# A change to a kernel

A Trainium2 kernel in raw Bass. Each change is traced through the code before it is run; then its result is given, and at the end why.

## The inputs

From the reference program:

~~~python
D_MODEL = 1024
BATCH = 1
SEQ = 256
DEPTH = 4
GRID_W = 64
CTX_LEN = 256
N_MIXERS = 3
EPS = 1e-6
NEG_INF = -1e30
ROPE_BASE = 10000.0
ADA_STD = 0.02
A_HEADS = 16
A_KV_HEADS = 4
A_HEAD_DIM = 64
A_WINDOW = 128
A_BLOCK = 128
A_WIDTH = A_HEADS * A_HEAD_DIM
A_KV_WIDTH = A_KV_HEADS * A_HEAD_DIM
A_IN = 2 * A_WIDTH + 2 * A_KV_WIDTH
B_HEADS = 8
B_NOPE = 128
B_ROPE = 64
B_VDIM = 128
B_Q_RANK = 256
B_KV_RANK = 128
B_BLOCK = 128
B_WIDTH = B_HEADS * B_VDIM
B_IN = B_Q_RANK + B_KV_RANK + B_ROPE + B_WIDTH
C_HEADS = 4
C_QK_DIM = 128
C_V_DIM = 256
C_QK_WIDTH = C_HEADS * C_QK_DIM
C_WIDTH = C_HEADS * C_V_DIM
C_CONV = 5
C_CHUNK = 128
C_IN = 2 * C_QK_WIDTH + 3 * C_WIDTH + 4 * C_HEADS
F_BIAS = 3.0
DEPTH_2 = 1
HEAD_DIM = 64
NSA_HEADS = 8
NSA_KV_GROUPS = 2
SWA_HEADS = 8
SWA_KV_GROUPS = 2
FOX_HEADS = 8
MIX_WIDTH = 8 * HEAD_DIM
N_BRANCH = 3
Q_BLOCK = 128
CMP_LEN = 32
CMP_STRIDE = 16
CMP_HIDDEN = 256
SLC_LEN = 64
SLC_TOPK = 8
NSA_WINDOW = 256
SWA_WINDOW = 128
def setup_inputs(seed=0):
    out = dict(first_inputs(seed))
    for name, value in second_inputs(seed + 1).items():
        if name != "x":
            out[name + "_2"] = value
    return out
def setup_inputs(seed=0):
    import zlib
    import numpy as np
    out = dict(_drawn_inputs(seed))
    spreads = {}
    factors = {'l0_sink': 8.0,
     'l1_g_qa': 3.462,
     'l3_sink': 8.0,
     'norm_mix_2': 3.319,
     'qk_gain_2': 5.247,
     'cmp_pos_2': 4.487,
     'sinks_2': 22.164,
     'conv_b_2': 6.197,
     'norm_ffn_2': 4.503}
    for name, (base, spread) in spreads.items():
        noise = np.random.default_rng([zlib.crc32(name.encode()), seed]).standard_normal(out[name].shape)
        drawn = base * np.exp(spread * noise) if base else spread * noise
        out[name] = jnp.asarray(drawn.astype(out[name].dtype))
    for name, factor in factors.items():
        out[name] = (out[name] * factor).astype(out[name].dtype)
    return out
~~~

## The kernel

This version passes the check below. Parts that the changes do not touch are left out, as marked.

~~~python
from contextlib import ExitStack
import numpy as np
import concourse.bass as bass
from concourse import mybir
F32 = mybir.dt.float32
ALU = mybir.AluOpType
ACT = mybir.ActivationFunctionType
AX_X = mybir.AxisListType.X
P = 128
D = 1024
DC = D // P
SEQ = 256
LT = SEQ // P
TILES = 2 * LT
HALF = 512
STRIP = 32
# ... lines 17 to 27 left out
A_HEADS, A_DIM = 16, 64
B_HEADS, B_NOPE, B_ROPE, B_V = 8, 128, 64, 128
B_QR, B_KVR = 256, 128
C_HEADS, C_QK, C_V, C_TAPS = 4, 128, 256, 5
# ... lines 32 to 36 left out
DOWN_PAIRS = [list(range(2 * _i, min(2 * _i + 2, FFC // 2))) for _i in range(DOWN_BLOCKS)]
# ... lines 38 to 45 left out
EARLY = 4
# ... lines 47 to 52 left out
LOWEST = -3.0e38
KINDS = ("window", "latent", "mlstm", "window")
# ... lines 55 to 62 stand in the diff
                     31: (0, 6, 8), 33: (1, 6, 8)},
                 1: {12: (0, 0, 2), 13: (0, 2, 4), 14: (1, 0, 2), 15: (1, 2, 4), 16: (0, 4, 8), 17: (1, 4, 6), 18: (1, 6, 8)},
                 2: {16: (0, 0, 2), 17: (0, 2, 3), 18: (0, 3, 4)},
                 3: {14: (0, 0, 3), 15: (0, 3, 6), 16: (1, 0, 3), 17: (1, 3, 6), 18: (0, 6, 8)}}
def weight_blocks():
    blocks = []
    blocks += [(f"0 {n}", BLOCK) for n in ("ada 2", "kv", "ada 3", "ada 0", "ada 1")]
    for layer, kind in enumerate(KINDS):
        if kind == "window":
            names = ("q0", "ada 4", "q1", "ada 5", "z0") if layer == 0 else ("q0", "q1", "kv", "z0")
            blocks += [(f"{layer} {n}", BLOCK) for n in names]
            blocks += [(f"{layer + (what == 'ada')} {what}{'' if what == 'z' else ' '}{i}", BLOCK) for what, i in BESIDE_BLOCKS[layer]]
# ... lines 75 to 94 left out
BLOCKS = weight_blocks()
BLOCK_AT = {name: i for i, (name, _) in enumerate(BLOCKS)}
# ... lines 97 to 132 left out
def group_stages():
    va = lambda n: ("va" * n)[:n]
    out = []
    for layer, kind in enumerate(KINDS):
        last = layer == len(KINDS) - 1
# ... lines 138 to 159 left out
        else:
            out += [(f"{layer} v", "a")] + last_turn + [(f"{layer} v", "a"), last_gate, (f"{layer} v", "aa")]
            out += [(f"{layer} gate logits", "v"), (f"{layer} gates", "v"), (f"{layer} quads", "vv"), gate, (f"{layer} quads", "vvv"), (f"{layer} cum", "v"), (f"{layer} z", "v"), (f"{layer} gT", "v"),
                    (f"{layer} z", "v" * 7)]
        if kind == "latent":
            out += [(stage, "v") for stage in beside_stages(layer)]
# ... lines 166 to 171 stand in the diff
            out += [(f"{layer} y1", "v")]
            if t:
# ... lines 174 to 178 left out
    owners = {"cum": "v", "hid": "a", "cumT": "v", "hidT": "a", "cmp begin": "v", "cmpT": "v", "sc": "v", "pT": "va", "m": "a", "br": "v"}
    for name, k, _ in branch_items():
        if name == "cmp" or (name in ("m", "sc") and k[1]):
            continue
        stage = "s branch" if name == "br" else "s cmp" if name == "cmp begin" else f"s {name}"
# ... lines 184 to 190 left out
for _stage, _owners in group_stages():
    STAGES.setdefault(_stage, []).extend(range(len(OWNERS), len(OWNERS) + len(_owners)))
    GROUP_STAGE += [_stage] * len(_owners)
    OWNERS += _owners
BESIDE_STAGES = [_n for _l in BESIDE for _n in beside_stages(_l)] + ["s m"]
# ... lines 196 to 202 stand in the diff
        BANK_OF.append(_last)
        BEFORE.append(None)
        continue
    if _stage.endswith(" late") and _stage != "0 late" or _g == STAGES["2 y0"][0]:
        BANK_OF.append(LATE_BANK)
        BEFORE.append(STAGES["2 y0"][0] if _stage == "3 late" else None)
        continue
# ... lines 210 to 216 stand in the diff
    BEFORE.append(_holder.get(_last))
    _holder[_last] = _g
# ... lines 219 to 223 left out
SLOT_OF = [Z_CHUNKS.index(c) for c in range(DC)]
# ... lines 225 to 239 left out
def build(nc, dram, out):
    with ExitStack() as ctx:
        def sbuf(name, shape):
            return ctx.enter_context(nc.sbuf_tensor(name, shape, F32))
        sems = {}
        def flag(name):
            if name not in sems:
                sems[name] = ctx.enter_context(nc.semaphore(name.replace(" ", "_")))
            return sems[name]
        ring = sbuf("ring", [P, RING, BLOCK])
        arena = sbuf("arena", [P, 8 * 4096])
        consts = sbuf("consts_sb", [P, 6 * P + 2 * SEQ])
        strip_sum = sbuf("strip_sum", [P, STRIP])
        masks = sbuf("masks_sb", [P, 4, HALF])
        vec = sbuf("vec", [P, N_VECTORS])
        gate_rows = sbuf("gate_rows", [P, 2, D])
        gate_turned = sbuf("gate_turned", [DC, 2, P])
        probs = sbuf("probs", [P, ROWS, HALF + 4])
        probs_t = sbuf("probs_t", [P, 2, HALF])
        key_bias = sbuf("key_bias", [P, 4])
        cond = sbuf("cond_sb", [P, DC, 2])
# ... lines 261 to 267 stand in the diff
        rstd = sbuf("rstd", [P, 80])
        power = sbuf("power", [P, 80])
        gates = sbuf("gates_sb", [P, TILES, 16])
        logf = sbuf("logf", [P, TILES, 8])
        gsum = sbuf("gsum", [P, TILES, 8])
        negf = sbuf("negf", [P, TILES, 8])
        table = sbuf("table_sb", [BUCKETS, 16])
        half_gain = sbuf("half_gain", [P, 16])
        region = lambda i, n=1: arena[:, 4096 * i:4096 * (i + n)]
        X, XN, HT, QT, KT, V, Z, R = (region(i) for i in range(8))
        tokens = lambda r, n=TILES: r[:, :n * D].rearrange("p (t d) -> p t d", t=n)
        feats = lambda r, w=HALF: r.rearrange("p (c t) -> p c t", t=w)
        x, xn, o, v, z = tokens(X), tokens(XN), tokens(XN), tokens(V), tokens(Z)
        y = v
        hT, qT, kT = feats(HT), feats(QT), feats(KT)
# ... lines 283 to 285 left out
        rows_of = {0: row_pairs(R), 1: row_pairs(XN), 3: row_pairs(R)}
        turned_of = {0: turned_pairs(KT[:, 2 * HALF:]), 1: turned_pairs(HT), 3: turned_pairs(KT[:, 2 * HALF:])}
        down = V[:, 0:4 * 384].rearrange("p (t n) -> p t n", t=TILES)
        rankT = XN[:, 0:3 * HALF].rearrange("p (c t) -> p c t", c=3)
# ... lines 290 to 295 left out
        token_sums = {layer: [quarter(r[:, 1024 * i:1024 * i + 1024]) for i in range(4)] for layer, r in ((0, Z), (1, QT), (2, R))}
        thirds = lambda r: [quarter(r[:, 1024 * i:1024 * i + 1024]) for i in range(3)]
# ... lines 298 to 303 stand in the diff
        grow = feats(R)
        gT, far_rows, far = probs_t[0:8, 0, :], probs_t[0:8, 1, 64:128].rearrange("p (a t) -> p a t", t=8), probs_t[:, 1, 0:64].rearrange("p (k t) -> p k t", k=8)
        near = XN.rearrange("p (u n) -> p u n", n=P)
        decay_rows = [[probs[:, 0, 0:HALF], probs[:, 1, 0:HALF]], [probs[:, 2, 0:HALF], probs_t[:, 0, :]], [HT[:, 0:HALF], HT[:, HALF:2 * HALF]]]
        decay_turned = HT[:, 2 * HALF:4 * HALF].rearrange("p (s n) -> p s n", s=2)
        oT = feats(R)
        neg_top, floor = logf, gsum
        shift_strip = probs_t[:, 1, 0:DC * STRIP].rearrange("p (k n) -> p k n", k=DC)
        gate_logits, small_logits = probs_t[0:16, 1, :], probs_t[:, 1, 0:SEQ]
        hT2 = HT[:, 0:2048].rearrange("p (c t) -> p c t", c=DC)
# ... lines 314 to 316 left out
        squares = [(X[:, 2048:4096], XN[:, 3200:3584]), (HT[:, 2048:4096], XN[:, 3584:3968])]
# ... lines 318 to 353 left out
        ident, turn, ones, upto, since = (cst(i) for i in range(5))
# ... lines 355 to 368 left out
        made, saved_v, saved_a = flag("made"), flag("saved_by_vector"), flag("saved_by_scalar")
# ... lines 370 to 392 left out
        for layer in (0, 1, 3):
# ... lines 394 to 471 left out
        for layer, kind in enumerate(KINDS):
# ... lines 473 to 491 left out
        for layer in (0, 1, 3):
# ... lines 493 to 504 left out
        def modulation_group(layer, which):
            return STAGES[f"{layer} {which}"][0]
# ... lines 507 to 510 left out
        def ring_block(name):
            i = BLOCK_AT[name]
            return ring[:, SLOT_AT[i], :], weights_in[SLOT_AT[i]], 16 * LOADS_IN_SLOT[i]
# ... lines 514 to 534 left out
        z_before, y_before, total, tanhs_before = {}, {}, 0, 0
        for layer in range(len(KINDS)):
# ... lines 537 to 554 left out
        def small_weights(b):
            return ring_block(f"s {SMALL[b]}")[0].rearrange("p (k n) -> p k n", k=DC)
        tokens_of = lambda t, j: hT2[:, 4 * j:4 * j + 4, rows(t)]
        small_token_sums = [XN[:, HALF * i:HALF * (i + 1)].rearrange("p (k n) -> p k n", n=P) for i in range(4)]
# ... lines 559 to 569 left out
            return [(mergedT[:, 4 * (i % 2):4 * (i % 2) + 4, rows(i // 2)], ps[:, :].rearrange("p (c t) -> p c t", c=4), 0.5, None)]
        def down_block(i):
# ... lines 572 to 578 stand in the diff
            def begin(g):
                assert g == groups_begun[0], (g, groups_begun, GROUP_STAGE[g])
                groups_begun[0] += 1
                return free_bank(g)
# ... lines 583 to 590 left out
            def weights(name):
                block_, arrived, value = ring_block(name)
                pe.wait_ge(arrived, value)
                return block_
            def project(g, pairs, out=None, stop_inc=True):
                ps = begin(g)
# ... lines 597 to 599 left out
                return last.then_inc(made, 1)
            def weights_done(name):
                block_free_at[BLOCK_AT[name]] = (made, groups_begun[0])
            def turn_group(g, sources):
# ... lines 604 to 609 left out
                last.then_inc(made, 1)
# ... lines 611 to 621 left out
            def half_modulation(half):
                g, w = modulation_group(0, f"scale{half}"), ring_block("0 ada 2")[0]
                pe.wait_ge(*((flag("first_half_in"), 16) if half == 0 else ring_block("0 ada 2")[1:]))
# ... lines 625 to 628 left out
            def half_turn(half):
                pe.wait_ge(saved_v, V_UPTO[modulation_group(0, f"scale{half}") + 1])
                ps = begin(modulation_group(0, f"scale{half} turn"))
                for j in range(2):
                    last = mm(ps[:, 2 * j:2 * j + 2], mod_row[:, rows(j)], strip_sum[:, 0:2], start=True, stop=True)
                last.then_inc(made, 1)
            def modulation_products(layer, i):
                which, blocks = modulation_of(layer, i)
                g, slot = modulation_group(layer, which), 2 * (EARLY - 1 - blocks.index(i))
                if i == blocks[0]:
                    free_bank(g)
                if i == blocks[-1]:
                    begin(g)
                w = weights(f"{layer} ada {i}")
                for k in range(DC):
                    strip = slice(STRIP * (k % 4), STRIP * (k % 4 + 1))
                    last = mm(bank[BANK_OF[g]][strip, :], cond_strip[:, k, slot:slot + STRIP], w[:, k * HALF:(k + 1) * HALF],
                              start=(i == blocks[0] and k < 4), stop=(i == blocks[-1] and k >= 4), tile_position=(0, strip.start))
                if i == blocks[-1]:
                    last.then_inc(made, 1)
                    weights_done(f"{layer} ada {i}")
                else:
# ... lines 651 to 656 stand in the diff
                for k in range(DC):
                    strip = slice(STRIP * (k % 4), STRIP * (k % 4 + 1))
                    last = mm(ps[strip, :], cond_strip[:, k, 2 * EARLY - 4:2 * EARLY - 4 + STRIP], w[:, k * HALF:(k + 1) * HALF],
                              start=(k < 4), stop=False, tile_position=(0, strip.start))
                last.then_inc(modulation_made, 1)
                modulations.append((layer, 5))
                block_free_at[BLOCK_AT[f"{layer} ada 5"]] = (modulation_made, len(modulations))
                pe.wait_ge(flag("unit_ready"), 1)
                pe.wait_ge(flag("late_sums_ready"), layer)
# ... lines 666 to 672 stand in the diff
                g, n = modulation_group(layer, turn_name(which)), 2 * len(MODULATION[layer][which])
                pe.wait_ge(saved_v, V_UPTO[modulation_group(layer, which) + 1])
                ps = begin(g)
                for j in range(4):
                    last = mm(ps[:, n * j:n * j + n], mod_row[:, rows(j)], strip_sum[:, 0:n], start=True, stop=True)
                last.then_inc(made, 1)
            def beside_step(layer, i):
# ... lines 680 to 686 left out
                if i in turns:
                    modulation_turn(layer + 1, "early")
                if layer in FIRST_OUTPUTS and i in FIRST_OUTPUTS[layer]:
                    first_outputs(layer, *FIRST_OUTPUTS[layer][i])
            def first_outputs(layer, t, a, b):
# ... lines 692 to 701 left out
                for slot in range(a, b):
                    if layer != 2:
                        done = 2 * t + slot // 4 if layer == 1 else slot // 2 * tiles + t
                        pe.wait_ge(w_saved, first_pair[layer] // 2 + done + 1)
# ... lines 706 to 708 left out
                if b == DC:
                    last.then_inc(made, 1)
            def z_products(layer, tiles, i, chunks):
# ... lines 712 to 719 left out
                if chunks[-1] == DC - 1:
                    last.then_inc(made, 1)
                    if i % 4 == 3:
                        weights_done(f"{layer} z{Z_CHUNKS[i] // 4}")
            def merge_products(j, chunks):
# ... lines 725 to 731 left out
                if chunks[-1] == DC - 1:
                    last.then_inc(made, 1)
                    if j % 2:
                        weights_done(f"s m{j // 2}")
            def strips(g, pairs, n):
                ps = begin(g)
                for k, (a, b) in enumerate(pairs):
                    strip = slice(STRIP * (k % 4), STRIP * (k % 4 + 1))
                    last = mm(ps[strip, 0:n], a, b, start=(k < 4), stop=(k >= len(pairs) - 4), tile_position=(0, strip.start))
                last.then_inc(made, 1)
            def cumulated():
# ... lines 743 to 746 left out
                mm(ps[:, 8:16], upto, logf[:, 1, :], start=False, stop=True).then_inc(made, 1)
            def cumulated_turn():
# ... lines 749 to 753 left out
                last.then_inc(made, 1)
# ... lines 755 to 759 left out
            def hidden_turn(w):
# ... lines 761 to 764 left out
                last.then_inc(made, 1)
            def compressed():
# ... lines 767 to 775 left out
                last.then_inc(made, 1)
                weights_done("s cmp_w2")
            def compressed_scores(part):
# ... lines 779 to 791 left out
                if part == SC_PARTS - 1:
                    last.then_inc(made, 1)
# ... lines 794 to 902 left out
            def attend_window(layer):
# ... lines 904 to 934 left out
                def outputs(k):
# ... lines 936 to 951 left out
                    for e in range(2):
                        value = slice(A_DIM * (q["kv"] + e), A_DIM * (q["kv"] + e + 1))
# ... lines 954 to 1019 left out
            def seven_products(layer, b, at_product=None, between=None):
# ... lines 1021 to 1059 left out
                product(6, part_of(hT, 1, 1), t4).then_inc(made, 1)
                weights_done(f"{layer} {QUADS[layer][b]}")
            def output_projection(layer, tiles):
                groups, src = y_groups(layer), oT if KINDS[layer] == "mlstm" else qT
                chunk = lambda k: SLOT_OF[k] if KINDS[layer] == "window" else k
                for half in range(2):
                    w = weights(f"{layer} out{half}")
                    for t in range(tiles):
# ... lines 1068 to 1075 left out
                        if half == 0 and t < (1 if KINDS[layer] == "mlstm" else 2):
                            done = max(b for g, _, b in FIRST_OUTPUTS[layer].values() if g == t)
                            if done < DC:
                                first_outputs(layer, t, done, DC)
# ... lines 1080 to 1085 stand in the diff
                    if layer < 3 and half:
                        late_modulation(layer + 1)
            def first_turn(c, tiles):
                ps = bank[BANK_OF[STAGES["0 hT"][c]]]
                for t in tiles:
                    last = nc.tensor.transpose(ps[:, rows(t)], xn[:, t, rows(c)], ident)
                return last
            def last_turns(chunks):
                for c in chunks:
                    begin(STAGES["0 hT"][c])
                    first_turn(c, (TILES - 1,)).then_inc(made, 1)
            def key_products(c, chunks):
                g, w = STAGES["0 qkv"][c], ring_block("0 kv")[0]
# ... lines 1099 to 1107 left out
                if chunks[-1] == DC - 1:
                    last.then_inc(made, 1)
# ... lines 1110 to 1113 left out
            def key_bias_turn():
# ... lines 1115 to 1118 left out
                last.then_inc(made, 1)
            def value_products(chunks):
                w = weights("0 kv")
                for k in chunks:
                    pe.wait_ge(flag("shifted_by_scalar") if k % 2 else flag("shifted_by_vector"), k // 2 + 1)
                    for t in range(TILES):
# ... lines 1125 to 1131 left out
                        if k == DC - 1:
                            last.then_inc(made, 1)
# ... lines 1134 to 1172 left out
            for layer, kind in enumerate(KINDS):
# ... lines 1174 to 1233 left out
                else:
# ... lines 1235 to 1257 left out
                    last.then_inc(made, 1)
# ... lines 1259 to 1272 left out
            def small_products(b, which):
# ... lines 1274 to 1276 left out
                for i in which:
# ... lines 1278 to 1299 left out
                    last.then_inc(made if i == 6 else small_made, 1)
# ... lines 1301 to 1320 left out
            last.then_inc(made, 1)
# ... lines 1322 to 1367 left out
            for f, g in enumerate(groups):
                gated_products(f, begin(g), rows(1) if f < 2 else slice(0, SEQ)).then_inc(made, 1)
# ... lines 1370 to 1409 left out
        def _(dve):
            vec_op = nc.vector
            steps = flag("vector_step")
            taken = [0]
            def step(ins):
                taken[0] += 1
                return ins.then_inc(steps, 1)
            def settle():
                dve.wait_ge(steps, taken[0])
            def wait_made(g):
                dve.wait_ge(made, g + 1)
# ... lines 1421 to 1434 left out
            def save_modulation(layer, which):
                ps = wait_made(modulation_group(layer, which))
                half = {"scale0": 0, "scale1": 1}.get(which[:6])
                if half is not None and "turn" in which:
                    at = slice(8 + 2 * half, 10 + 2 * half)
                    vec_op.tensor_tensor(mod[:, at, :], ps[:, 0:4].rearrange("p (j r) -> p j r", r=2),
                                         vcol("0 b_ada")[:, at].unsqueeze(2).broadcast_to([P, 2, 2]), ALU.add).then_inc(saved_v, 1)
                elif "turn" not in which:
                    n = HALF if half is None else SEQ
                    vec_op.tensor_copy(mod_row[:, 0:n], ps[:, 0:n]).then_inc(saved_v, 1)
                else:
                    blocks = MODULATION[layer]["early" if which == "turn" else which[:-5]]
                    at, n = slice(4 * blocks[0], 4 * blocks[-1] + 4), len(blocks)
                    vec_op.tensor_tensor(mod[:, at, :].rearrange("p (i j) r -> p i j r", j=4),
                                         ps[:, 0:8 * n].rearrange("p (j i r) -> p i j r", i=n, r=2),
                                         vcol(f"{layer} b_ada")[:, at].rearrange("p (i j) -> p i j", j=4).unsqueeze(3)
                                         .broadcast_to([P, n, 4, 2]), ALU.add).then_inc(saved_v, 1)
# ... lines 1452 to 1458 left out
            def scale_columns(layer):
                dve.wait_ge(saved_v, V_UPTO[modulation_group(layer, "turn") + 1])
                vec_op.scalar_tensor_tensor(mod[:, 8:16, :], mod[:, 8:16, :], 1.0,
                                            vcol(f"{layer} g_pre").unsqueeze(2).broadcast_to([P, 8, 2]), ALU.add, ALU.mult)\
                    .then_inc(flag("mod_ready"), 1)
                dve.wait_ge(flag("mod_ready"), layer)
            def first_scale(part):
                dve.wait_ge(saved_v, V_UPTO[modulation_group(0, f"scale{part} turn") + 1])
# ... lines 1467 to 1471 left out
            def add_shift():
                dve.wait_ge(saved_v, V_UPTO[modulation_group(0, "shift turn") + 1])
# ... lines 1474 to 1482 left out
            def scale_gates(layer):
                dve.wait_ge(saved_v, V_UPTO[modulation_group(layer, "late turn") + 1])
# ... lines 1485 to 1492 left out
            def normalise(root, t):
                dve.wait_ge(flag("roots_done"), root_at[f"{root} {t}"])
                vec_op.tensor_scalar(xn[:, t, :], x[:, t, :], rstd[:, t:t + 1], None, ALU.mult).then_inc(flag("normed"), 1)
# ... lines 1496 to 1527 left out
            def attend_window(layer):
# ... lines 1529 to 1548 left out
                def save_output(k):
                    q = pairs[2 * k]
                    dve.wait_ge(w_out, k0 + k + 1)
                    if layer == 1:
                        heads = slice(q["h"], q["h"] + 4)
# ... lines 1554 to 1556 left out
                    vec_op.tensor_tensor(
                        qT[:, 2 * q["q"]:2 * q["q"] + 2, rows(q["t"])],
                        o_bank[(k0 + k) % 2][:, 0:2 * P].rearrange("p (c t) -> p c t", c=2),
# ... lines 1560 to 1565 stand in the diff
                        rotate(8 + i, 9 + i)
                    if 1 <= i <= n:
# ... lines 1568 to 1639 left out
            def save_branch(i):
                (m, half, t), g = branch_of[i], STAGES["s branch"][i]
                cols = slice(HALF * half, HALF * (half + 1))
# ... lines 1643 to 1646 left out
                vec_op.scalar_tensor_tensor(dst, merge[m][t][:, cols], 1.0, ps[:, :], ALU.add, ALU.mult).then_inc(saved_v, 1)
# ... lines 1648 to 1715 left out
            def finish_log_forget(rows_of, target, value):
                dve.wait_ge(flag("softplus"), value)
                dve.wait_ge(flag("forget_ready"), value)
# ... lines 1719 to 1731 left out
            def combine(layer, b, between):
                at, g, scale = FIRST_QUAD[layer] + b, STAGES[f"{layer} quads"][b], QUAD_SCALE[layer]
                first, total, other = pair_of(first_part), pair_of(part_sum), pair_of(other_sum)
# ... lines 1735 to 1745 left out
                add(total, 2, first, 0).then_inc(parts_v, 1)
                between("second")
                dve.wait_ge(parts_made, 6 * at + 4)
                add(other, 3, total, 2).then_inc(parts_v, 1)
                between("third")
                dve.wait_ge(parts_made, 6 * at + 5)
                add(total, 4, total, 3).then_inc(parts_v, 1)
                add(target(1, 1), 3, total, 4).then_inc(parts_v, 1)
# ... lines 1754 to 1757 left out
                dve.wait_ge(made, g + 1)
                add(target(1, 0), 6, total, 4).then_inc(saved_v, 1)
                between("last")
            def mlstm(layer):
# ... lines 1762 to 1869 left out
                def products(i):
# ... lines 1871 to 1873 left out
                    for d in range(2):
                        row, cols = decay_rows[i % 3][d], q["used"][d]
# ... lines 1876 to 1878 left out
                def reciprocals(i):
                    q, s = decay[i], 2 * i % SLOTS
                    sums, out = stat[:, 2, s:s + 2], stat[:, 3, s:s + 2]
# ... lines 1882 to 1887 left out
                def both_directions(i):
                    q, s = decay[i], 2 * i % SLOTS
                    d = 1 - q["base"]
                    base, other, cols = decay_rows[i % 3][q["base"]], decay_rows[i % 3][d], q["used"][d]
# ... lines 1892 to 1894 left out
                def save_output(i):
                    q = decay[i]
                    cols = slice(C_V * q["h"], C_V * (q["h"] + 1))
# ... lines 1898 to 1900 left out
                def normalise_head(j):
                    t, h = j // C_HEADS, j % C_HEADS
                    dve.wait_ge(flag("roots_done"), root_at[f"{layer} head {j}"])
                    cols = slice(C_V * h, C_V * (h + 1))
                    vec_op.scalar_tensor_tensor(o[:, t, cols], o[:, t, cols], rstd[:, 16 + 4 * t + h:17 + 4 * t + h],
                                                z[:, t, cols], ALU.mult, ALU.mult).then_inc(flag("heads_normed"), 1)
# ... lines 1907 to 1923 left out
                                     half_gain[:, 0:4].unsqueeze(2).broadcast_to([P, 4, P]), ALU.mult).then_inc(saved_v, 1)
            def halves(region_, tiles):
# ... lines 1926 to 1948 stand in the diff
                    half, t = i // tiles, i % tiles
                    ps = wait_made(groups[i])
                    dve.wait_ge(flag("y_squared"), y_before[layer] + i + 1)
                    cols = slice(HALF * half, HALF * (half + 1))
                    vec_op.tensor_tensor(y[:, t, cols], ps[:, :], gate_rows[:, t // LT, cols], ALU.mult).then_inc(saved_v, 1)
                dve.wait_ge(flag("gate_rows_in"), 16 * (layer + 1))
                for t in range(tiles):
# ... lines 1956 to 1961 stand in the diff
                    gated(tiles + t)
                    if layer == 3 and t:
# ... lines 1964 to 1970 left out
                    if layer < 3 and t == tiles - 1:
                        save_modulation(layer + 1, "late")
# ... lines 1973 to 1975 left out
            settle()
            dve.wait_ge(flag("strip_cleared"), 1)
            vec_op.tensor_scalar(cond_strip[:, :, 2 * EARLY - 2:2 * EARLY], cond[:, :, :], 0.5, None, ALU.mult).then_inc(flag("cond_ready"), 1)
# ... lines 1979 to 1989 left out
            for layer, kind in enumerate(KINDS):
# ... lines 1991 to 2040 left out
                elif kind == "latent":
# ... lines 2042 to 2081 left out
                    wait_saved(dve, f"{layer} v")
                    dve.wait_ge(flag("z_gated"), 8)
# ... lines 2084 to 2090 stand in the diff
            vec_op.tensor_tensor(rev, ps[0:16, 0:384], rev_mask, ALU.add).then_inc(saved_v, 1)
            save("s p", second_inputs, range(0, 1))
# ... lines 2093 to 2115 left out
            def combine_small(b, between):
# ... lines 2117 to 2144 left out
                dve.wait_ge(made, STAGES["s small quads"][b] + 1)
# ... lines 2146 to 2197 left out
            for i, g in enumerate(groups_of("s out")):
                t, half = i // 2, i % 2
                cols = slice(HALF * half, HALF * (half + 1))
                ps = wait_made(g)
                vec_op.tensor_tensor(x[:, t, cols], x[:, t, cols], ps[:, :], ALU.add).then_inc(saved_v, 1)
# ... lines 2203 to 2210 left out
            def subtract_down(i):
                n, w = len(DOWN_PAIRS[i]), down_block(i)
                t1, t2, t4 = (r[:, 0:n, :] for r in down_sums[i % 2])
                _, arrived, value = ring_block(f"s down{i}")
                dve.wait_ge(arrived, value)
# ... lines 2216 to 2271 left out
        def _(sc):
            act_op = nc.scalar.activation
            def wait_made(g):
                sc.wait_ge(made, g + 1)
# ... lines 2276 to 2287 left out
            def square_x(t):
                act_op(xn[:, t, :], x[:, t, :], ACT.Square, accum_out=sq[:, t:t + 1]).then_inc(flag("squares_made"), 1)
# ... lines 2290 to 2297 left out
            def add_shift():
                sc.wait_ge(saved_v, V_UPTO[modulation_group(0, "shift turn") + 1])
# ... lines 2300 to 2384 left out
            def square_compressed():
                wait_saved(sc, "s cmp")
                act_op(hid[0:30, 0, 0:DIM2], kc, ACT.Square, accum_out=sq[0:30, 76:77]).then_inc(flag("kc_squared"), 1)
# ... lines 2388 to 2405 left out
            def softplus(target, logits, value):
                sc.wait_ge(flag("forget_ready"), value)
                at = flag("softplus_step")
                act_op(target, logits, ACT.Abs).then_inc(at, 1)
                sc.wait_ge(at, 2 * value - 1)
                act_op(target, target, ACT.Exp, scale=-1.0).then_inc(at, 1)
                sc.wait_ge(at, 2 * value)
# ... lines 2413 to 2495 left out
                    last = act_op(oT[:, 4 + j, rows(t)], ps[:, rows(j)], ACT.Identity, bias=0.0, scale=half_gain[:, 4 + j:5 + j])
                last.then_inc(saved_a, 1)
            def squares_of_y(layer, tiles):
                for i, g in enumerate(y_groups(layer)):
                    half, t = i // tiles, i % tiles
                    if half == 0 and t == 0 and layer < 3:
                        sc.wait_ge(flag("mod_ready"), layer + 1)
                    if KINDS[layer] == "mlstm" and half == 0 and t == 2:
                        save_heads(3)
                    ps = wait_made(g)
                    act_op(xn[:, t, HALF * half:HALF * (half + 1)], ps[:, :], ACT.Square,
                           accum_out=sq[:, 4 + 2 * t + half:5 + 2 * t + half]).then_inc(flag("y_squared"), 1)
                    if half and t:
                        save_tile(layer + 1, t - 1)
                    if half:
                        sc.wait_ge(flag("x_done"), x_before[layer] + t + 1)
# ... lines 2512 to 2514 left out
            for layer, kind in enumerate(KINDS):
# ... lines 2516 to 2524 left out
                if kind == "window":
# ... lines 2526 to 2528 left out
                    if not layer:
                        sc.wait_ge(saved_v, V_UPTO[STAGES["0 bias turn"][0] + 1])
# ... lines 2531 to 2621 left out
        def _(pool):
            steps = flag("gpsimd_step")
            taken = [0]
            def step(ins):
                taken[0] += 1
                ins.then_inc(steps, 1)
                pool.wait_ge(steps, taken[0])
# ... lines 2629 to 2631 left out
                nc.gpsimd.tensor_tensor(rstd[:, a:b], rstd[:, a:b], power[:, a:b], ALU.pow).then_inc(flag("roots_done"), 1)
            def load_masks(which):
# ... lines 2634 to 2642 stand in the diff
            def root_of_x(name):
                squares[0] += 1
# ... lines 2645 to 2648 left out
            def weight_differences(layer, b):
                at, (block_, arrived, value) = FIRST_QUAD[layer] + b, ring_block(f"{layer} {QUADS[layer][b]}")
                w = block_.rearrange("p (k n) -> p k n", k=DC)
                t1, t2, t4 = weight_sums[layer][b]
                pool.wait_ge(arrived, value)
# ... lines 2654 to 2659 left out
            def last_difference(layer, b):
# ... lines 2661 to 2663 left out
                if b:
                    pool.wait_ge(made, STAGES[f"{layer} quads"][b - 1] + 1)
                pool.wait_ge(sums_made, 4 * at + 2)
                nc.gpsimd.tensor_tensor(t4, part_of(w, 0, 1), t2, ALU.subtract).then_inc(sums_made, 1)
            def swap_pairs(first, last):
                for i in range(first, last):
                    ready, value, src = swaps[i]
                    slot = i % SWAPS
                    pool.wait_ge(ready, value)
# ... lines 2673 to 2699 left out
            for layer, kind in enumerate(KINDS):
                if layer == 3:
                    pool.wait_ge(made, STAGES["3 hT"][-1] + 1)
                    pool.dma_start(rev_hot, dram["rev_hot"]).then_inc(flag("rev_in"), 16)
                    pool.dma_start(rev_mask, dram["rev_mask"]).then_inc(flag("rev_in"), 16)
                if kind == "window":
                    if layer == 0:
                        pool.wait_ge(saved_v, V_UPTO[STAGES["0 bias turn"][0] + 1])
# ... lines 2708 to 2763 left out
            def small_differences(b):
                w, (_, arrived, value) = small_weights(b), ring_block(f"s {SMALL[b]}")
                t1, t2, t4 = small_sums[b % 2]
                pool.wait_ge(arrived, value)
                if b >= 2:
                    pool.wait_ge(made, STAGES["s small quads"][b - 2] + 1)
# ... lines 2770 to 2814 left out
            def subtract_down(i):
                w, (_, arrived, value) = down_block(i), ring_block(f"s down{i}")
                pool.wait_ge(arrived, value)
# ... lines 2818 to 2826 left out
        def _(sp):
# ... lines 2828 to 2833 left out
            for i, (name, used) in enumerate(BLOCKS):
                slot, before = SLOT_AT[i], PREVIOUS[i]
                if before in block_free_at:
                    used_by, value = block_free_at[before]
                    sp.wait_ge(used_by, value)
                elif before is not None:
                    sp.wait_ge(flag("down_used"), before - BLOCK_AT["s down0"] + 1)
# ... lines 2841 to 2857 left out
            for i, (t, half) in enumerate(((0, 0), (0, 1), (1, 1), (1, 0))):
                cols = slice(HALF * half, HALF * (half + 1))
                sp.wait_ge(flag("out_ready"), i + 1)
                sp.dma_start(out[0, rows(t), cols], x[:, t, cols]).then_inc(flag("out_written"), 16)
# ... lines 2862 to 2869 left out
def lay_out_weights(w):
    out = {}
    for layer, kind in enumerate(KINDS):
# ... lines 2873 to 2898 left out
    at, cols = 0, {}
# ... lines 2900 to 2902 left out
        cols[n] = w_in[:, at:at + k]
# ... lines 2904 to 2920 left out
        at = slice(2 * P * i, 2 * P * (i + 1))
# ... lines 2922 to 2931 left out
    for layer in range(len(KINDS)):
# ... lines 2933 to 2953 left out
def shape_constants():
    eye = np.eye(P, dtype=np.float32)
    turn = np.zeros((P, P), np.float32)
# ... lines 2957 to 3008 left out
~~~

## The check

Each version is built for the chip and then run in the instruction-level simulator with its race detector on. The run must end, and the outputs must be finite and agree with the reference within bounds. A version can fail by a data race, a semaphore race, a deadlock, NaN or inf, wrong values, a read of memory that it has not written, or a refusal by the build. The simulator fills memory that was never written with NaN and refuses most reads of bytes that still belong to an earlier tile.

## Change 1, to the kernel above

~~~diff
--- before.py
+++ after.py
@@ -55,8 +55,7 @@
 NEXT = (1, 2, 3, "s")
 MODULATION_STEPS = [("ada", _i, 8, _at) for _i, _at in enumerate((0, 1, 3, 7))] + [("turn", 0, 0, 11)]
 LATENT_STEPS = [("ada", _i, 8, _at) for _i, _at in enumerate((0, 1, 2, 8))] + [("turn", 0, 0, 10)]
-BESIDE = {0: [("z", 1, 4, 0), ("z", 2, 4, 2), ("z", 3, 4, 4), ("ada", 0, 8, 6), ("ada", 1, 8, 9), ("z", 4, 4, 10),
-              ("z", 5, 4, 14), ("z", 6, 4, 16), ("ada", 2, 8, 18), ("z", 7, 4, 19), ("ada", 3, 8, 22), ("turn", 0, 0, 24)],
+BESIDE = {0: [("z", 1, 4, 0), ("z", 2, 4, 2), ("z", 3, 4, 4), ("z", 4, 4, 8), ("z", 5, 4, 12), ("z", 6, 4, 16), ("z", 7, 4, 20)],
           1: LATENT_STEPS, 2: MODULATION_STEPS, 3: [("z", _i, 4, 2 * _i - 2) for _i in range(1, 8)]}
 BESIDE_BLOCKS = {0: [("ada", 0), ("ada", 1), ("z", 1), ("ada", 2), ("ada", 3)], 3: [("z", 1)]}
 FIRST_OUTPUTS = {0: {25: (0, 0, 2), 26: (0, 2, 4), 27: (1, 0, 2), 28: (1, 2, 4), 29: (0, 4, 6), 30: (1, 4, 6),
@@ -166,6 +165,8 @@
         if kind == "mlstm":
             out += [(f"{layer + 1} early", "v"), (f"{layer + 1} turn", "v")]
             out += [(f"{layer} oT", va(6)), (f"{layer} y0", "vv"), (f"{layer} oT", "va"), (f"{layer} y0", "vv")]
+        elif layer == 0:
+            out += [("0 y0", "vvv"), ("1 early", "v"), ("0 y0", "v"), ("1 turn", "v")]
         else:
             out += [(f"{layer} y0", "v" * q_tiles)]
         for t in range(q_tiles):
@@ -196,7 +197,7 @@
 BESIDE_STAGES += [f"s {_n}" for _n in ("cum", "hid", "cumT", "hidT", "cmp", "cmpT", "sc", "pT")]
 BESIDE_GROUPS = [_g for _n in BESIDE_STAGES for _g in STAGES[_n]] + STAGES["s branch"][:8]
 BESIDE_GROUPS += STAGES["2 oT"][:6] + STAGES["0 y0"][:2] + STAGES["1 y0"][:2] + STAGES["2 y0"][:2] + STAGES["3 y0"][:2]
-LATE_BANK, ONE_BANK = 4, [f"0 z{_i}" for _i in range(4, 8)]
+LATE_BANK = 4
 BANK_OF, BEFORE, _holder, _last = [], [], {}, -1
 for _g, _stage in enumerate(GROUP_STAGE):
     if _stage.endswith("quads"):
@@ -210,7 +211,7 @@
     if _g < len(START_BANKS):
         _last = START_BANKS[_g]
     elif _g in BESIDE_GROUPS:
-        _last = _last if _stage in ONE_BANK else (_last + 1) % 2
+        _last = (_last + 1) % 2
     else:
         _last = 2 if _stage in ("0 y0", "1 y0") and GROUP_STAGE[_g - 1] == _stage and _last < 2 else (_last + 1) % BANKS
     BANK_OF.append(_last)
@@ -261,7 +262,7 @@
         mod = sbuf("mod", [P, 24, 2])
         mod_row = sbuf("mod_row", [P, HALF])
         neg_sink = sbuf("neg_sink", [P, A_HEADS])
-        unit = sbuf("unit", [P, STRIP + 1])
+        unit = sbuf("unit", [P, STRIP + 2 * EARLY])
         cond_strip = sbuf("cond_strip", [P, DC, STRIP + 2 * EARLY - 2])
         stat = sbuf("stat", [P, 5, SLOTS])
         sq = sbuf("sq", [P, 80])
@@ -298,6 +299,9 @@
         weight_sums = {0: [thirds(KT[:, 1024:4096])] * 2, 1: [thirds(KT)] * 2, 2: [thirds(r) for r in (KT, KT, KT, XN, XN)]}
         z_opened = [probs[:, i, 0:HALF] for i in range(2)]
         modulation_sums = [probs[:, r, 0:HALF] for r in range(2)]
+        early_sums = [[XN[:, HALF * (2 * i + r):HALF * (2 * i + r + 1)] for r in range(2)] for i in range(EARLY)]
+        unit_row = lambda m: unit[:, 2 * EARLY - 1 - m:2 * EARLY - 1 - m + STRIP]
+        no_row = unit[:, 2 * EARLY:]
         first_part, part_sum, other_sum = probs[:, 2, 0:HALF], probs_t[:, 0, :], probs_t[:, 1, :]
         qk_tanh = probs[:, :, 0:HALF]
         og = tokens(KT)
@@ -572,7 +576,9 @@
             n = len(DOWN_PAIRS[i])
             return ring_block(f"s down{i}")[0][:, 0:2 * D * n].rearrange("p (a k h n) -> p a k h n", a=n, k=2, h=2)
         block = ctx.enter_context(nc.Block())
-        block_free_at, groups_begun, modulations = {BLOCK_AT[f"{_l} ada 4"]: (flag("late_sums_ready"), _l) for _l in range(1, 4)}, [0], []
+        groups_begun, modulations = [0], []
+        block_free_at = {BLOCK_AT[f"{_l} ada 4"]: (flag("late_sums_ready"), _l) for _l in range(1, 4)}
+        block_free_at |= {BLOCK_AT[f"1 ada {_i}"]: (flag("early_sums_ready"), _i + 1) for _i in range(EARLY)}
         @block.tensor
         def _(pe):
             mm = nc.tensor.matmul
@@ -651,6 +657,21 @@
                     last.then_inc(modulation_made, 1)
                     modulations.append((layer, i))
                     block_free_at[BLOCK_AT[f"{layer} ada {i}"]] = (modulation_made, len(modulations))
+            def early_modulation():
+                ps = begin(modulation_group(1, "early"))
+                pe.wait_ge(flag("unit_ready"), 1)
+                pe.wait_ge(flag("early_sums_ready"), EARLY)
+                for i, sums in enumerate(early_sums):
+                    for half in range(2):
+                        for r in range(2):
+                            strip, cols = slice(STRIP * (2 * half + r), STRIP * (2 * half + r + 1)), slice(SEQ * half, SEQ * half + SEQ)
+                            if i == 0:
+                                last = mm(ps[strip, :], no_row if half else unit_row(r), sums[r], start=True, stop=False,
+                                          tile_position=(0, strip.start))
+                            else:
+                                last = mm(ps[strip, cols], unit_row(2 * i + r), sums[r][:, cols], start=False, stop=(i == EARLY - 1),
+                                          tile_position=(0, strip.start))
+                last.then_inc(made, 1)
             def late_modulation(layer):
                 g, w = modulation_group(layer, "late"), weights(f"{layer} ada 5")
                 ps = begin(g)
@@ -666,7 +687,7 @@
                 for half in range(2):
                     for r in range(2):
                         strip, cols = slice(STRIP * (2 * half + r), STRIP * (2 * half + r + 1)), slice(SEQ * half, SEQ * half + SEQ)
-                        last = mm(ps[strip, cols], unit[:, 1 - r:1 - r + STRIP], modulation_sums[r][:, cols],
+                        last = mm(ps[strip, cols], unit_row(r), modulation_sums[r][:, cols],
                                   start=False, stop=True, tile_position=(0, strip.start))
                 last.then_inc(made, 1)
             def modulation_turn(layer, which):
@@ -1080,6 +1101,10 @@
                         else:
                             project(groups[half * tiles + t],
                                     [(src[:, chunk(k), rows(t)], w[:, k * HALF:(k + 1) * HALF]) for k in range(DC)])
+                        if layer == 0 and half == 0 and t == 2:
+                            early_modulation()
+                        if layer == 0 and half == 0 and t == 3:
+                            modulation_turn(1, "early")
                         if half and t:
                             turn_tile(f"{NEXT[layer]} hT", t - 1, 4 * (layer + 1))
                     weights_done(f"{layer} out{half}")
@@ -1560,6 +1585,8 @@
                         zT[:, q["h"] // 2:q["h"] // 2 + 3:2, rows(q["t"])], ALU.mult).then_inc(w_saved, 1)
                 for i in range(n + QUAD_OUT):
                     beside_step(layer, i)
+                    if layer == 0 and 1 <= i <= EARLY * DC:
+                        early_sum(i - 1)
                     if i < n:
                         row_maximum(i)
                     if layer == 0 and i < 2:
@@ -1926,23 +1953,28 @@
                 def outputs(i, ps):
                     return [(region_[:, i % tiles, HALF * (i // tiles):HALF * (i // tiles + 1)], ps[:, :], None, None)]
                 return outputs
+            def add_chunk(w, k, totals, done):
+                for r in range(2):
+                    chunk, by = w[:, k * HALF:(k + 1) * HALF], cond_strip[:, k, 2 * EARLY - 2 + r:2 * EARLY - 1 + r]
+                    if k == 0:
+                        step(vec_op.tensor_scalar(totals[r], chunk, by, None, ALU.mult))
+                    elif (k, r) == (DC - 1, 1):
+                        settle()
+                        vec_op.scalar_tensor_tensor(totals[r], chunk, by, totals[r], ALU.mult, ALU.add).then_inc(done, 1)
+                    else:
+                        dve.wait_ge(steps, taken[0] - 1)
+                        step(vec_op.scalar_tensor_tensor(totals[r], chunk, by, totals[r], ALU.mult, ALU.add))
             def late_sums(layer, chunks):
                 w, arrived, value = ring_block(f"{layer} ada 4")
                 dve.wait_ge(arrived, value)
                 if chunks[0] == 0 and layer == 3:
                     dve.wait_ge(d_turned, len(decay))
                 for k in chunks:
-                    for r in range(2):
-                        total, chunk, by = modulation_sums[r], w[:, k * HALF:(k + 1) * HALF], cond_strip[:, k, 2 * EARLY - 2 + r:2 * EARLY - 1 + r]
-                        if k == 0:
-                            step(vec_op.tensor_scalar(total, chunk, by, None, ALU.mult))
-                            continue
-                        if (k, r) == (DC - 1, 1):
-                            settle()
-                            vec_op.scalar_tensor_tensor(total, chunk, by, total, ALU.mult, ALU.add).then_inc(flag("late_sums_ready"), 1)
-                        else:
-                            dve.wait_ge(steps, taken[0] - 1)
-                            step(vec_op.scalar_tensor_tensor(total, chunk, by, total, ALU.mult, ALU.add))
+                    add_chunk(w, k, modulation_sums, flag("late_sums_ready"))
+            def early_sum(at):
+                w, arrived, value = ring_block(f"1 ada {at // DC}")
+                dve.wait_ge(arrived, value)
+                add_chunk(w, at % DC, early_sums[at // DC], flag("early_sums_ready"))
             def residual(layer, tiles):
                 groups = y_groups(layer)
                 def gated(i):
@@ -1956,6 +1988,10 @@
                     if KINDS[layer] == "mlstm" and t == 2:
                         save_heads(3)
                     gated(t)
+                    if layer == 0 and t > 1:
+                        save_modulation(1, ("early", "turn")[t - 2])
+                        if t == 3:
+                            scale_columns(1)
                     if layer < 3 and t in (1, 2):
                         late_sums(layer + 1, range(4 * t - 4, 4 * t))
                 for t in range(tiles):
@@ -2084,7 +2120,7 @@
                     attend_window(layer)
                 else:
                     mlstm(layer)
-                if layer < 3:
+                if 0 < layer < 3:
                     scale_columns(layer + 1)
                 residual(layer, tiles)
             ps = wait_made(STAGES["s rev"][0])
@@ -2634,9 +2670,9 @@
                 pool.dma_start(masks[:, :, :].rearrange("p s k -> p (s k)"), dram["masks"][which]).then_inc(flag("masks_in"), 16)
             step(nc.gpsimd.memset(probs_t[:, 1, :], 0.0))
             nc.gpsimd.memset(cond_strip[:, :, :], 0.0).then_inc(flag("strip_cleared"), 1)
-            step(nc.gpsimd.memset(unit[:, 0:1], 0.0))
-            step(nc.gpsimd.memset(unit[:, 2:STRIP + 1], 0.0))
-            nc.gpsimd.memset(unit[:, 1:2], 1.0).then_inc(flag("unit_ready"), 1)
+            step(nc.gpsimd.memset(unit[:, 0:2 * EARLY - 1], 0.0))
+            step(nc.gpsimd.memset(unit[:, 2 * EARLY:], 0.0))
+            nc.gpsimd.memset(unit[:, 2 * EARLY - 1:2 * EARLY], 1.0).then_inc(flag("unit_ready"), 1)
             step(nc.gpsimd.memset(power[:, :], -0.5))
             step(nc.gpsimd.memset(sq[:, 76:80], 0.0))
             squares = [0]
~~~

### Trace

1. Hunks in order.
 - BESIDE[0] loses its five "ada"/"turn" entries; the z entries 4 to 7 now stand at steps 8, 12, 16, 20.
 - group_stages gives layer 0 the order y0 ×3, "1 early", y0, "1 turn".
 - ONE_BANK is removed, so groups 0 z4 to 0 z7 alternate between banks 0 and 1.
 - `unit` grows from 33 to 40 columns.
 - `early_sums`, `unit_row` and `no_row` are new; `early_sums` lies in XN.
 - `block_free_at` is pre-filled for 1 ada 0..3 from semaphore early_sums_ready.
 - `early_modulation` is new on the tensor queue, and late_modulation uses `unit_row(r)`.
 - output_projection calls early_modulation after (half 0, t 2) and the turn after (half 0, t 3).
 - attend_window on the vector queue calls early_sum(i-1) for 1 <= i <= 32.
 - add_chunk is factored out of late_sums.
 - residual, for layer 0, saves "early" after gated(2), then saves "turn" and runs scale_columns(1) after gated(3).
 - The earlier `scale_columns(layer + 1)` call is now limited to layers 1 and 2.
 - The GpSimd memsets follow the new `unit` width.

2. `unit`: the memsets cover 0:7 and 8:40 with zero and column 7 with one. `unit_row(m)` is columns 7-m to 39-m, so the one sits at index m. For m = 0 the slice is 7:39, and for m = 7 it is 0:32. `no_row = unit[:, 8:]` is 32 zero columns. Both zero memsets go through `step`, which waits, and the third increments unit_ready, which the PE waits on. For late_modulation, unit_row(0) has its one at 0 and unit_row(1) at 1, the same rows as the old `unit[:, 1-r:...]`. Growth is 28 bytes per partition. Every read of `unit` is written first.

3. Values of the early sums: add_chunk sums chunk k times cond column r per partition. In early_modulation, i=0 opens each strip over all 512 columns with start=True. For half 1 that opening uses no_row, which yields zeros. Half 0 opens with unit_row(r) over all 512 columns, so block 0 is complete there. For i = 1..3 the half 0 strips add columns 0:256 and the half 1 strips add 256:512, on rows 2i+r. Block 0 is counted once, and each column half of blocks 1..3 once. The turn sums the strips through strip_sum. Row order was formerly slot = 2*(3 - index), with the strip slice starting at that slot and the cond pair at columns 6:8; at slot 6 the pair sits at row 0, at slot 0 at row 6. So block i is on rows 2i and 2i+1, as in the new code.

4. add_chunk ordering: at k=0, two steps (r=0, r=1). At k=1, r=0 it waits for taken-1, which covers the r=0 write two steps back; the last element settles fully. For the last pair, (7,0) is a step, and (7,1) settles and then increments the done flag. Within one block the chain is ordered. With early_sum at i-1 = 0..31, blocks finish at i = 8, 16, 24, 32, giving early_sums_ready 1..4; `block_free_at` uses i+1 for block i. Does the loop reach i=32? FIRST_OUTPUTS[0] has keys 31 and 33, so steps reach at least 33.

5. Group order on the PE: `begin` asserts the order. Half 0 issues y0 t=0, 1, 2, then "1 early", then y0 t=3, then "1 turn". The stage list gives `vvv`, early, `v`, turn. These agree. modulation_turn waits for `saved_v` up to the group after "early", so the DVE must save early first.

6. XN occupancy: `early_sums[i][r]` is XN columns 512*(2i+r) onward, and xn tile t half h is columns 1024t+512h. So squares_of_y, which writes `xn[:, t, HALF * half:...]`, hits early_sums[t][half]. Is the square for t=0 kept after the PE's read of early_sums[0][0]? Its only visible guards are `wait_made(g)` for y0 t=0, which precedes early_modulation on the PE, and `sc.wait_ge(flag("mod_ready"), layer + 1)` at half 0, t 0. For layer 0 that value is 1. scale_columns(1) supplies it after the turn, so the wait would protect XN. The next point is whether the wait can ever be met.

7. Who increments mod_ready: scale_columns ends with `.then_inc(flag("mod_ready"), 1)` and `dve.wait_ge(flag("mod_ready"), layer)`. Calls for layers 1, 2, 3 give values 1, 2, 3. The wait for its own completion at value `layer` only makes sense if no other increment exists. The bodies of first_scale and add_shift are partly left out; an increment there would make that self-wait vacuous, and the printed lines show none.

8. The vector queue in residual(0), first pass. With `if 0 < layer < 3`, no scale_columns(1) precedes it. At t=0 it runs gated(0): `ps = wait_made(groups[0])`, then `dve.wait_ge(flag("y_squared"), y_before[0] + 0 + 1)`. With z_before and y_before counting from the start, that is the first layer 0 square. y_squared is incremented by the ScalarE activation in squares_of_y, which follows `mod_ready >= 1` on the strict FIFO ScalarE queue. mod_ready reaches 1 only from scale_columns(1), which now sits behind gated(0), gated(1), gated(2), save early, gated(3) and save turn on the same DVE queue.

9. Does anything break the circle? ScalarE waits mod_ready 1 before square 0. DVE waits y_squared for square 0 before gated(0), and scale_columns(1) comes later in its program order. The Trainium skill's hang page names an unsatisfiable set of semaphore waits as a kernel-level cause. Before the change, scale_columns(1) came before residual, fed by the turn made beside attention, so the wait was already met. The diff does not touch squares_of_y or `gated`. The PE also stalls, at the latest in modulation_turn, which needs "early" saved, and that sits after gated(2).

10. Remaining places, briefly. Dropping ONE_BANK alternates banks for z groups; the beside steps of z4 to z7 are spaced four apart and free_bank gates them, though its body is left out. The `0 ada 4` block and late_sums(1) keep their use at t=1, 2, also behind gated(0). Whether XN is free of its hT reads when early_sum starts at i=1 depends on lines left out; the q, k and v projections need hT complete first.

11. Weighing: the ScalarE to DVE cycle through mod_ready and y_squared holds on every schedule in layer 0, before any output is written. Were mod_ready raised earlier by an unseen line, the squares would overwrite early_sums in XN with nothing to order them, a race. The printed lines give only the cycle, so a hang is forecast.

Verdict before the run: it deadlocks (chance of passing: 4 in 100).

### Result

The version deadlocked.

~~~text
DeadlockException: Deadlock detected!
simulate(): machine quiescent with 50 timeline(s) still parked — deadlock:
  core 0 I-10653: parked on SemWait { wait: SyncWait { sync_type: semaphore, id: 194, ant_name: Some("y_squared"), wait_mode: sem_ge_imm, wait_value: Some(5), wait_reg: None }, receive_overhead_ns: 35 }
  core 0 I-11410: parked on SemWait { wait: SyncWait { sync_type: semaphore, id: 108, ant_name: Some("made"), wait_mode: sem_ge_imm, wait_value: Some(43), wait_reg: None }, receive_overhead_ns: 0 }
  core 0 I-1279: parked on SemWait { wait: SyncWait { sync_type: semaphore, id: 109, ant_name: Some("saved_by_vector"), wait_mode: sem_ge_imm, wait_value: Some(29), wait_reg: None }, receive_overhead_ns: 29 }
[cut]
~~~

## Trying a fix

Steps 8 and 9 hold: `sc.wait_ge(flag("mod_ready"), layer + 1)` precedes square 0, while `scale_columns(1)` follows `gated(0)`. In the cut message, I-10653 at y_squared 5 is likely GpSimd's root of tile 0. Repair: wait at half 1; step 6's XN overlap needs a made wait.

~~~diff
--- before.py
+++ after.py
@@ -2535,5 +2535,7 @@
                 for i, g in enumerate(y_groups(layer)):
                     half, t = i // tiles, i % tiles
-                    if half == 0 and t == 0 and layer < 3:
+                    if layer == 0 and i == 0:
+                        wait_made(modulation_group(1, "early"))
+                    if half == (1 if layer == 0 else 0) and t == 0 and layer < 3:
                         sc.wait_ge(flag("mod_ready"), layer + 1)
                     if KINDS[layer] == "mlstm" and half == 0 and t == 2:
~~~

Squares 0 to 3 no longer need mod_ready, so gated(0) to gated(3) and scale_columns(1) can run. The visible save_tile calls come after the moved wait. Waiting for "1 early" keeps squares off XN until the PE has read early_sums. The new risk is a cycle if the bank of "1 early" or of the third y0 group needs a gated tile, or if the ring holds back "1 ada 4"; both rest on left-out lines but look unlikely. Chance of passing: 72 in 100.

The patched version passed the check.

The run confirms that the later `mod_ready` wait ends the deadlock, and that the bank and ring risks, which rested on left-out lines, did not arise; nothing was run on a chip. The patch cures the fault. It gives up running squares 0 to 2, and the `gated` calls behind them, before the "1 early" products finish. Neither condition of the one hunk was tested alone. Another scratch region for those squares could replace the added wait for "1 early", but not the move of the `mod_ready` wait.

## Why change 1 failed

Two in-order engines that each hold back the increment the other waits for form an unsatisfiable set of semaphore waits. The Trainium skill's page on debugging hangs names such a set as a cause of a kernel hang. Before the change `scale_columns(layer + 1)` ran ahead of `residual(layer, tiles)` for layer 0 too, so the wait of ScalarE could be met. A chip would hang too (not run).

The trace in hindsight. Steps 8 and 9 decided it.

Step 10 is false in "The `0 ada 4` block and late_sums(1)": `ring_block(f"{layer} ada 4")` with layer 1 names "1 ada 4".

Step 7 rested on left-out bodies of `first_scale` and `add_shift`; the printed part of the message does not show the `mod_ready` wait, but the deadlock, together with the pass once that wait was moved, settles that no unseen increment met it. Step 8 assumed that `y_before[0]` starts the count, also left out. Step 10's doubts about bank release and `XN` reads rested on left-out lines; the patched version, which keeps those lines, passed the check.

Step 11's conditional overwrite of `early_sums` is absent in the patched version: the half 0 squares wait for the `made` count of "1 early", and the half 1 squares of layer 0 also follow the `mod_ready` wait.

To carry over. When a semaphore's producer is moved later on an in-order engine, list each engine that waits on it and check that nothing now ahead of the producer needs work queued behind that wait.
